# A change to a kernel

A Trainium2 kernel in raw Bass. Each change is traced through the code before it is run; then its result is given, and at the end why.

## The inputs

From the reference program:

~~~python
D_MODEL = 1024
BATCH = 1
SEQ = 256
DEPTH = 2
HEAD_DIM = 64
ATTN_Q_HEADS = 8
ATTN_KV_HEADS = 2
ATTN_GROUP = ATTN_Q_HEADS // ATTN_KV_HEADS
ATTN_WIDTH = ATTN_Q_HEADS * HEAD_DIM
ATTN_KV_WIDTH = ATTN_KV_HEADS * HEAD_DIM
WINDOW = 128
ATTN_BLOCK = 128
RWKV_HEADS = 8
RWKV_WIDTH = RWKV_HEADS * HEAD_DIM
DECAY_LORA = 64
ICLR_LORA = 64
GATE_LORA = 128
RWKV_SIZES = (RWKV_WIDTH, RWKV_WIDTH, RWKV_WIDTH, DECAY_LORA, ICLR_LORA, GATE_LORA)
RWKV_COLS = sum(RWKV_SIZES)
RWKV_LN_EPS = 64e-5
RET_HEADS = 8
RET_WIDTH = RET_HEADS * HEAD_DIM
RET_CHUNK = 128
ROPE_BASE = 10000.0
N_BRANCH = 3
IN_SIZES = (ATTN_WIDTH, ATTN_KV_WIDTH, ATTN_KV_WIDTH, RWKV_COLS,
            RET_WIDTH, RET_WIDTH, RET_WIDTH, RET_WIDTH, N_BRANCH * D_MODEL)
IN_WIDTH = sum(IN_SIZES)
D_FF = -((-8 * D_MODEL) // (3 * 256)) * 256
NORM_EPS = 1e-6
DEPTH_2 = 1
MIX_WIDTH = D_MODEL
MLSTM_WIDTH = MIX_WIDTH // 2
MLSTM_HEADS = 4
MLSTM_HEAD_DIM = MLSTM_WIDTH // MLSTM_HEADS
MLSTM_CHUNK = 128
def setup_inputs(seed=0):
    out = dict(first_inputs(seed))
    for name, value in second_inputs(seed + 1).items():
        if name != "x":
            out[name + "_2"] = value
    return out
def setup_inputs(seed=0):
    import zlib
    import numpy as np
    out = dict(_drawn_inputs(seed))
    spreads = {}
    factors = {'attn_q_norm_g': 8.0,
     'attn_k_norm_g': 8.0,
     'attn_sinks': 29.424,
     'rwkv_w2': 8.0,
     'rwkv_k_k': 7.343,
     'rwkv_k_a': 4.51,
     'rwkv_lnx_g': 4.644,
     'rwkv_lnx_b': 4.991,
     'b_ada_2': 2.696,
     'g_mix_2': 5.49,
     'conv_qk_b_2': 34.292,
     'mlstm_norm_g_2': 8.0,
     'conv_hy_b_2': 3.012,
     'hy_freq_2': 5.851,
     'hyena_norm_g_2': 8.0,
     'g_ffn_2': 5.645,
     'g_final_2': 8.007}
    for name, (base, spread) in spreads.items():
        noise = np.random.default_rng([zlib.crc32(name.encode()), seed]).standard_normal(out[name].shape)
        drawn = base * np.exp(spread * noise) if base else spread * noise
        out[name] = jnp.asarray(drawn.astype(out[name].dtype))
    for name, factor in factors.items():
        out[name] = (out[name] * factor).astype(out[name].dtype)
    return out
~~~

## The kernel

This version passes the check below. Parts that the changes do not touch are left out, as marked.

~~~python
import math
from contextlib import ExitStack
import numpy as np
import concourse.bass as bass
import concourse.mybir as mybir
from concourse.alu_op_type import AluOpType as ALU
F32 = mybir.dt.float32
U32 = mybir.dt.uint32
F32R = mybir.dt.float32r
ACT = mybir.ActivationFunctionType
AX = mybir.AxisListType.X
P = 128
T = 256
TT = T // P
D = 1024
KD = D // P
# ... lines 17 to 19 left out
HB = HEADS * HD // P
# ... lines 21 to 29 left out
B_AK, B_AV, B_R, B_K, B_V, B_LORA, B_GD, B_AQ, B_RQ, B_RK, B_RV, B_RG, B_GATE = (
    0, 1, 2, 6, 10, 14, 15, 16, 20, 24, 28, 32, 36)
RW_BLOCKS = 14
# ... lines 33 to 37 left out
LAYER_SLOTS, TWO_SLOTS, EXPERT_SLOTS = 45, 12, 12
START, TWO_BLOCKS = RING, 20
N_PROJ, N_ADA, N_MIX, N_OUT, N_FFN, N_DOWN = 30, 6, 12, 4, 22, 8
# ... lines 41 to 43 left out
Q_OUT = N_PROJ + N_ADA + 1 + N_MIX
Q_FFN = Q_OUT + N_OUT
Q_DOWN = Q_FFN + N_FFN
LAYER_BLOCKS = Q_DOWN + N_DOWN
S_ADA, S_MIX, S_OUT, S_FFN, S_DOWN = [15, 16, 17, 18, 20, 21], [19, 22, 23], 24, 26, 37
SLOT_DONE = [0] * LAYER_SLOTS
for _n in range(15):
    SLOT_DONE[_n] = 2 * _n + 2
for _s, _q in list(zip(S_ADA, Q_ADA)) + [(_s, _q[-1]) for _s, _q in zip(S_MIX, Q_MIX)]:
    SLOT_DONE[_s] = _q + 1
for _n in range(N_OUT // 2):
    SLOT_DONE[S_OUT + _n] = Q_OUT + 2 * _n + 2
for _n in range(N_FFN // 2):
# ... lines 57 to 63 stand in the diff
BASE_LEVEL, LEVELS = 5, 7
BLOCK = 1 << BASE_LEVEL
GROUPS = 2 * TT
SPLIT_A = 8
SPLIT = list(range(SPLIT_A)) + list(range(S_OUT, LAYER_SLOTS))
C_ID, C_ONES, C_BD, C_PERM, C_DUP, C_COS, C_SIN = 0, 128, 256, 384, 512, 768, 1024
C_LVL = 1280
C_GRAM = C_LVL + (LEVELS - BASE_LEVEL) * P
# ... lines 72 to 75 left out
C_N = C_HALF + 2
PL_G1, PL_G2, PL_QN, PL_KN, PL_MU, PL_W0, PL_A0, PL_KK, PL_KA, PL_RK, PL_LG, PL_LB, PL_SINK = (
    0, 8, 16, 17, 18, 32, 36, 40, 44, 48, 52, 56, 60)
PL_N = PL_SINK + 16
# ... lines 80 to 88 left out
def layer_constants():
# ... lines 90 to 103 left out
    for n in range(BASE_LEVEL, LEVELS):
        m = 1 << n
        at = C_LVL + (n - BASE_LEVEL) * P
        c[:, at:at + P] = (p // (2 * m) == f // (2 * m)) & (p // m % 2 == 0) & (f // m % 2 == 1)
# ... lines 108 to 154 left out
def pack_second(a):
    rows = lambda v: np.concatenate([v, np.zeros((P - v.shape[0],) + v.shape[1:], v.dtype)], axis=0)
    b = a["b_in_2"][0]
    bias = np.concatenate([b[:2048], b[2064:]])
    parts = [columns(a["g_mix_2"][0]), columns(a["g_ffn_2"][0]), columns(a["g_final_2"]), columns(bias),
# ... lines 160 to 164 left out
def build(nc, io):
    ctx = ExitStack()
    with ctx:
# ... lines 168 to 179 left out
        con = sb("con", [P, C_N])
        par = sb("par", [P, PL_N])
        lora = sb("lora", [P, 1024])
        proj = sb("proj", [P, 60, T])
# ... lines 184 to 189 left out
        bias = sb("bias", [P, 4])
# ... lines 191 to 226 left out
        GT, Y = w_(7168, HB, T), w_(8192, HB, T)
        GM = w_(9216, HEADS, 3 * P)
        SHIFT = w_(0, RW_BLOCKS, T)
# ... lines 230 to 242 left out
        XU_H, XU_L = rounded("xu_h", "tri", 0, [KD, T]), rounded("xu_l", "tri", KD * T, [KD, T])
        high_a, high_f = rounded("high_a", "proj", 28 * T, [2, SLOT]), rounded("high_f", "work", 8192, [2, SLOT])
        ring_low = rounded("ring_low", "ring", 0, [RING, SLOT])
        XH_A, XL_A = rounded("xh_a", "work", 9216, [KD, T]), rounded("xl_a", "work", 11264, [KD, T])
        XH_F, hT_low = rounded("xh_f", "work", 3072, [KD, T]), rounded("hT_low", "hT", 0, [KD, T])
        HID_H, HID_low = rounded("hid_h", "proj", 28 * T, [FB, T]), rounded("hid_low", "proj", 0, [FB, T])
        def width(n):
            return FB * P if n >= S_DOWN else SLOT
# ... lines 251 to 258 left out
        block_done = sem("block_done")
        const_loaded, par_loaded = sem("const_loaded"), sem("par_loaded")
        x_loaded, lora_loaded, con_loaded = sem("x_loaded"), sem("lora_loaded"), sem("con_loaded")
# ... lines 262 to 265 left out
        act_taken, dve_taken, silu_ready = sem("act_taken"), sem("dve_taken"), sem("silu_ready")
        high_ready, low_dve, low_pool, vec_order = sem("high_ready"), sem("low_dve"), sem("low_pool"), sem("vec_order")
# ... lines 268 to 278 left out
        layer_sems = range(z_ready.num, oc_ready.num + 1)
        assert sorted(s.num for s in L.values()) == list(layer_sems)
        def done(l, q):
            return START + LAYER_BLOCKS * l + q + 1
# ... lines 283 to 361 left out
        def second_sync(sp, load, by_rows):
            for n in range(TWO_SLOTS):
                if n < RING:
                    sp.wait_ge(block_done, BASE2 - (RING - 1 - n))
                else:
                    m = n - RING + 1
                    sp.wait_ge(block_done, BASE2 + (2 * m if m <= 8 else 16 + m - 8))
                s = n % RING
                if n < 8:
                    at, cols = IN2_ORDER[n]
# ... lines 372 to 374 left out
            sp.wait_ge(block_done, BASE2 + TWO_BLOCKS)
            with sp.Fori(0, EXPERTS) as e:
                for n in range(EXPERT_SLOTS):
                    sp.wait_ge(expert_slots, EXPERT_SLOTS * e + EXPERT_SLOTS + n - RING_E + 1)
                    sp.sem_inc(slot_freed, 1)
# ... lines 380 to 387 left out
            sp.wait_ge(h2_ready, 3)
            sp.dma_start(io["yT"].rearrange("(k p) t -> p k t", p=P), hT[:, :, :]).then_inc(out_done, 16)
            sp.wait_ge(out_done, 16)
        def second_pool(pool):
            pool.wait_ge(layer_go, LAYERS)
        def second_tensor(pe):
# ... lines 394 to 404 left out
            def product(q, weight, moving, kn, n_blocks=2, m=P, hyena_at=None):
# ... lines 406 to 415 left out
                mm.then_inc(block_done, 1)
# ... lines 417 to 457 left out
            def mlstm():
# ... lines 459 to 466 left out
                for d in range(2):
                    for t in range(TT):
                        at = 4 * (2 * d + t)
# ... lines 470 to 561 left out
            def experts():
# ... lines 563 to 568 left out
                pe.sem_inc(scattered, 1)
# ... lines 570 to 606 left out
            pe.sem_inc(expert_slots, EXPERT_SLOTS)
# ... lines 608 to 611 left out
        def second_scalar(act):
            na = nc.scalar
            def root(n):
                act.wait_ge(ss2, n)
                na.activation(STD2, PS[:, 2, 0:T], ACT.Sqrt, bias=epsc, scale=1.0 / D).then_inc(std2, 1)
            def four_roots(n):
                act.wait_ge(r_ss, n)
                na.activation(E2F.rearrange("p a b -> p (a b)"), banks(2, 2), ACT.Sqrt, bias=epsc, scale=1.0 / P).then_inc(r_std, 1)
            act.wait_ge(par_loaded, 16 * LAYERS)
            act.wait_ge(lora_loaded, 16 * LAYERS)
            act.dma_start(c2, io["constants_2"]).then_inc(two_loaded, 16)
            act.dma_start(wrt, io["router"]).then_inc(two_loaded, 16)
            act.dma_start(hyw1, io["hy_w1_2"][0]).then_inc(two_loaded, 16)
            act.dma_start(hyw2, io["hy_w2_2"][0]).then_inc(two_loaded, 16)
            act.dma_start(HYW3[0:64, :], io["hy_w3_2"][0]).then_inc(two_loaded, 16)
            act.dma_start(DELTA, io["hy_deltas_2"].partition_broadcast(P).rearrange("p o n -> p (o n)")).then_inc(two_loaded, 16)
            def proj_out(lo, hi):
                for q in range(lo, hi):
                    act.wait_ge(block_done, BASE2 + q + 1)
                    at = IN2_BLOCKS[q // 2]
                    for b in range(2):
                        if at is None:
                            n = 2 * (q % 2) + b
                            ins = na.activation(G4[0:H2, n, :], PS[0:H2, q % 2, T * b:T * (b + 1)], ACT.Identity,
                                                bias=p2[0:H2, P2_BG + n:P2_BG + n + 1])
                        else:
                            n = at + 2 * (q % 2) + b
                            ins = na.activation(proj[:, n, :], PS[:, q % 2, T * b:T * (b + 1)], ACT.Sigmoid if at == 12 else ACT.Identity,
                                                bias=p2[:, P2_BIN + n:P2_BIN + n + 1])
                    ins.then_inc(act2, 1)
# ... lines 642 to 647 left out
            def filter_spectra(lo, hi):
                for i in range(lo, hi):
                    o, s, kt = i // 4, i // 2 % 2, i % 2
                    act.wait_ge(kf_ready, i + 1)
                    na.activation(KF[:, kt, o, s, :], PS[:, 4 + i % 4, :], ACT.Copy).then_inc(kf_out, 1)
# ... lines 653 to 670 left out
            na.activation(LF[0:H2], LF[0:H2], ACT.Ln, bias=onec[0:H2, :]).then_inc(ln_rows, 1)
            act.wait_ge(m_tr, 1)
            for t in range(TT):
                na.activation(VT2[:, t, :], PS[:, 6 + t, :], ACT.Copy).then_inc(m_out, 1)
            proj_out(8, 9)
            act.wait_ge(m_tr, 2)
            na.activation(small[:, 0:16], PS[:, 5, 0:16], ACT.Copy).then_inc(m_out, 1)
            act.wait_ge(rows_ready, 2)
            na.activation(EMR[0:H2], EMR[0:H2], ACT.Exp, scale=-1.0).then_inc(em_rows, 1)
            for h in range(H2):
                act.wait_ge(m_em, h + 1)
                na.activation(EMS.rearrange("p a b -> p (a b)"), PS[:, 4, :], ACT.Copy).then_inc(m_emo, 1)
# ... lines 683 to 685 left out
            for o in range(2):
                act.wait_ge(z_tr, o + 1)
                for t in range(TT):
                    na.activation(ZTOK[:, t, :], PS[:, 6 + t, :], ACT.Copy).then_inc(z_out, 1)
# ... lines 690 to 693 left out
            for i in range(4):
                t, g = i // 2, i % 2
                act.wait_ge(tok2, i + 1)
                na.activation(tok_high[:, t, 512 * g:512 * (g + 1)], PS[:, 4 + i, :], ACT.Copy).then_inc(tok2_out, 1)
# ... lines 698 to 700 left out
            na.activation(IG.rearrange("p a b -> p (a b)"), PS[:, 2, 0:32], ACT.Copy).then_inc(ix_out, 1)
            for k in range(KD):
                act.wait_ge(xs_psum, k + 1)
                na.activation(XS[:, :, k, :], banks(4 + k % 4, 1, EXPERTS, CAP), ACT.Copy).then_inc(xs_out, 1)
            with act.Fori(0, EXPERTS) as e:
# ... lines 706 to 708 left out
                na.activation(HTE, PS[:, 4, :], ACT.Copy).then_inc(ht_out, 1)
            root(3)
        def second_vector(dve):
            nv = nc.vector
            count = [0]
            def link(ins):
                count[0] += 1
                ins.then_inc(vec2, 1)
                dve.wait_ge(vec2, count[0])
# ... lines 718 to 862 left out
            def low_tokens(lo, hi):
                for i in range(lo, hi):
                    t, c = i // 2, slice(512 * (i % 2), 512 * (i % 2) + 512)
                    dve.wait_ge(tok2_out, i + 1)
                    nv.tensor_tensor(tok_low[:, t, c], PS[:, 4 + i, :], tok_high[:, t, c].bitcast(F32), ALU.subtract).then_inc(tok2_low, 1)
            def route():
# ... lines 869 to 873 left out
                nv.tensor_tensor(LOG, lg, wide(m), ALU.subtract).then_inc(rt_max, 1)
# ... lines 875 to 927 left out
            for n in range(4):
                dve.wait_ge(block_done, BASE2 + 16 + n + 1)
# ... lines 930 to 946 left out
        def _(sp):
            def load(slot, pieces):
                for dst, src in pieces:
                    sp.dma_start(dst, src).then_inc(ring_full[slot], 16)
# ... lines 951 to 957 left out
            for l in range(LAYERS):
                for n in range(LAYER_SLOTS):
                    if n >= RING:
                        sp.wait_ge(block_done, START + LAYER_BLOCKS * l + SLOT_DONE[n - RING])
                    else:
                        sp.wait_ge(block_done, START + LAYER_BLOCKS * l - (RING - 1 - n))
                    sp.sem_inc(slot_freed, 1)
                    s = n % RING
                    if n in S_ADA:
# ... lines 967 to 972 stand in the diff
                        by_rows(io["w_out"][l][:, 512 * (n - S_OUT):512 * (n - S_OUT + 1)], s, 512)
                    elif n < S_DOWN:
                        c = 256 * (n - S_FFN)
                        load(s, [(ring[:, s, 2048 * g:2048 * (g + 1)].rearrange("p (k n) -> p k n", n=256),
                                  io[("w_ffn_gate", "w_ffn_up")[g]][l][:, c:c + 256].rearrange("(k p) n -> p k n", p=P))
                                 for g in range(2)])
                    else:
                        c = P * (n - S_DOWN)
                        by_rows(io["w_ffn_down"][l][:, c:c + P], s, P)
            second_sync(sp, load, by_rows)
        @block.gpsimd
        def _(pool):
            pool.memset(bias[:, 0:1], EPS).then_inc(bias_set, 1)
            pool.memset(bias[:, 1:2], LNX_EPS).then_inc(bias_set, 1)
            pool.memset(bias[:, 2:3], 1.0).then_inc(bias_set, 1)
            def low_parts(l, lo, hi):
                for j in range(lo, hi):
                    n = SPLIT[j]
                    c = slice(width(n) // 2, width(n))
                    w = ring[:, n % RING, c]
# ... lines 993 to 1004 stand in the diff
                low_parts(l, 5, SPLIT_A)
                pool.wait_ge(oa_out, 3)
                pool.memset(w_(9216, 3072), 0.0).then_inc(gm_zero, 1)
                cos = con[:, C_COS:C_COS + T].unsqueeze(1).broadcast_to([P, HB, T])
                for n, at in enumerate((B_RQ, B_RK)):
                    x = proj[:, at:at + HB, :]
                    pool.wait_ge(rot_ready, n + 1)
# ... lines 1012 to 1014 left out
                low_parts(l, SPLIT_A, SPLIT_A + 2)
                pool.wait_ge(layer_fin, 3 * (l + 1))
                pool.sem_clear(layer_sems)
                pool.sem_inc(layer_go, 1)
                low_parts(l, SPLIT_A + 2, len(SPLIT))
            second_pool(pool)
        @block.tensor
        def _(pe):
            nt = nc.tensor
            def taken(l, q):
                if q >= 2:
                    pe.wait_ge(act_taken if BY_ACT[q - 2] else dve_taken, taken_at(l, q - 2))
                elif l:
                    pe.wait_ge(dve_taken, taken_at(l - 1, LAYER_BLOCKS + q - 2))
            def ada(l, n):
# ... lines 1030 to 1036 left out
                mm.then_inc(block_done, 1)
            def ada_columns(l):
                taken(l, Q_COLS)
                pe.wait_ge(dve_taken, taken_at(l, Q_ADA[-1]))
                for b in range(4):
                    mm = nt.matmul(PS[:, bank(l, Q_COLS), N_ADA * b:N_ADA * (b + 1)], mod_rows[:, P * b:P * (b + 1)], con[:, C_SEL:C_SEL + N_ADA],
                                   start=True, stop=True)
                mm.then_inc(block_done, 1)
            def product(l, q, weight, moving, kn, n_blocks=2):
# ... lines 1046 to 1049 left out
                mm.then_inc(block_done, 1)
            def first_product(l, i, q, n, weight):
                j = SPLIT.index(n)
                m = 2 * l + i
                h, w = high(n), ring_low[:, n % RING, :]
                pe.wait_ge(high_ready, len(SPLIT) * l + j + 1)
                taken(l, q)
                for b in range(2):
                    out = PS[:, bank(l, q), T * b:T * (b + 1)]
                    for k in range(KD):
# ... lines 1060 to 1062 left out
                        nt.matmul(out, h[:, c:c + P], XU_H[:, k, :], start=(k == 0), stop=False)
                    if b == 0:
                        if m == 0:
                            pe.wait_ge(con_loaded, 16)
                        norm_sums(m, 0, KD)
                        pe.wait_ge(xu_low, KD * (m + 1))
                    for k in range(KD):
                        c = weight(b, k)
# ... lines 1071 to 1077 stand in the diff
                mm.then_inc(block_done, 1)
# ... lines 1079 to 1085 stand in the diff
                    out = PS[:, bank(l, q), T * b:T * (b + 1)]
                    for k in range(kn):
                        c = weight(b, k)
                        nt.matmul(out, h[:, c:c + P], high_x[:, k, :], start=(k == 0), stop=False)
                        nt.matmul(out, w[:, c:c + P], high_x[:, k, :], start=False, stop=False)
                    if b == 0 and low_at is not None:
                        pe.wait_ge(h_ready, low_at)
                    for k in range(kn):
                        c = weight(b, k)
                        mm = nt.matmul(out, h[:, c:c + P], low_x[:, k, :], start=False, stop=(k == kn - 1))
                mm.then_inc(block_done, 1)
# ... lines 1097 to 1105 left out
                    s, half = q // 2 % RING, q % 2
                    if half == 0:
                        pe.wait_ge(ring_full[s], full(l, q // 2))
                    product(l, q, lambda b, k: ring[:, s, 512 * k + P * (2 * half + b):512 * k + P * (2 * half + b + 1)],
                            lambda k: hT[:, k, :], KD)
            def split_project(l, lo, hi):
                for q in range(lo, hi):
# ... lines 1113 to 1124 stand in the diff
                mm.then_inc(signal, 1)
            def lora_products():
                pe.wait_ge(lora_in, 2)
                for b in range(HB):
                    mm = nt.matmul(PS[:, 2 + b // 2, T * (b % 2):T * (b % 2 + 1)], lora[0:64, P * b:P * (b + 1)],
                                   proj[0:64, B_LORA, :], start=True, stop=True)
                mm.then_inc(lora_done, 1)
                for b in range(HB):
                    mm = nt.matmul(PS[:, 4 + b // 2, T * (b % 2):T * (b % 2 + 1)], lora[64:128, P * b:P * (b + 1)],
                                   proj[64:128, B_LORA, :], start=True, stop=True)
# ... lines 1135 to 1139 left out
            def rwkv_prep():
# ... lines 1141 to 1144 left out
                for t in range(TT):
                    for b in range(HB):
                        mm = nt.transpose(PS[:, 4 + t, P * b:P * (b + 1)], proj[:, B_V + b, P * t:P * (t + 1)], ident)
# ... lines 1148 to 1176 left out
            def rwkv_grams(t):
                cols = slice(P * t, P * (t + 1))
# ... lines 1179 to 1253 left out
            def attention(l):
# ... lines 1255 to 1270 left out
                for r, (t, heads) in enumerate(ROUNDS):
# ... lines 1272 to 1274 left out
                    for n, h in enumerate(heads):
                        at = n * w
# ... lines 1277 to 1329 left out
            def mix(l, br, lo, hi):
                src, at, ready = ((proj, B_AQ, oa_out), (Y, 0, ob_ready), (proj, B_RQ, oc_ready))[br]
# ... lines 1332 to 1335 left out
                for i in range(lo, hi):
                    product(l, Q_MIX[br][i], lambda b, k: ring[:, s, D * k + P * (2 * i + b):D * k + P * (2 * i + b + 1)],
                            lambda k: src[:, at + k, :], HB)
            def out(l):
                pe.wait_ge(h_ready, 6 * l + 3)
                for n in range(2):
                    for i in range(2):
                        split_product(l, Q_OUT + 2 * n + i, S_OUT + n, lambda b, k: 512 * k + P * (2 * i + b), XH_F, hT_low, KD)
            def ffn(l):
                for n in range(N_FFN // 2):
                    for g in range(2):
                        q, w = Q_FFN + 2 * n + g, lambda b, k: 2048 * g + 256 * k + P * b
                        if n + g == 0:
                            first_product(l, 1, q, S_FFN, w)
                        elif n == 0:
                            split_product(l, q, S_FFN, w, XU_H, XU_L, KD)
                        else:
                            if n == 1 and g == 0:
                                pe.wait_ge(h_ready, 6 * l + 4)
                            split_product(l, q, S_FFN + n, w, XH_F, hT_low, KD, low_at=6 * l + 5 if n == 1 and g == 0 else None)
                pe.wait_ge(h_ready, 6 * l + 6)
                for n in range(N_DOWN):
                    split_product(l, Q_DOWN + n, S_DOWN + n, lambda b, k: P * k, HID_H, HID_low, FB, 1)
            pe.sem_inc(block_done, START)
            for l in range(LAYERS):
# ... lines 1361 to 1385 left out
                pe.sem_inc(layer_fin, 1)
                out(l)
                ffn(l)
            pe.wait_ge(dve_taken, taken_at(LAYERS - 1, LAYER_BLOCKS - 1))
# ... lines 1390 to 1392 left out
        def _(act):
            na = nc.scalar
            def proj_out(l, lo, hi):
                for q in range(lo, hi):
                    act.wait_ge(block_done, done(l, q))
                    f = ACT.Copy
                    if 2 * q >= B_GATE:
                        f = ACT.Sigmoid
                    elif 2 * q >= B_RG:
                        f = ACT.Silu
                    na.activation(proj[:, 2 * q:2 * q + 2, :].rearrange("p a b -> p (a b)"), PS[:, bank(l, q), :], f).then_inc(act_taken, 1)
            def high_weights(l, *slots):
                for n in slots:
                    act.wait_ge(ring_full[n % RING], full(l, n))
                    if n in (1, 2):
                        act.wait_ge(block_done, done(l, -1))
                    elif n - 2 in SPLIT:
                        act.wait_ge(block_done, done(l, SLOT_DONE[n - 2] - 1))
                    w = slice(0, width(n))
                    na.activation(high(n)[:, w], ring[:, n % RING, w], ACT.Copy).then_inc(high_ready, 1)
            def norm_root(m):
# ... lines 1414 to 1420 stand in the diff
                for n, (dst, col) in enumerate(((X1, PL_W0), (AT, PL_A0))):
                    act.wait_ge(lora_done, n + 1)
                    for b in range(HB):
                        na.activation(dst[:, b, :], PS[:, 2 + 2 * n + b // 2, T * (b % 2):T * (b % 2 + 1)], ACT.Sigmoid,
                                      bias=par[:, col + b:col + b + 1]).then_inc(lora_out, 1)
                act.wait_ge(lora_done, 3)
                for n in range(2):
                    na.activation(GT[:, 2 * n:2 * n + 2, :].rearrange("p a b -> p (a b)"), PS[:, 6 + n, :], ACT.Copy).then_inc(lora_out, 1)
            def rwkv_prep():
# ... lines 1430 to 1432 left out
                for t in range(TT):
                    na.activation(VTOK[:, t, :], PS[:, 4 + t, :], ACT.Copy).then_inc(tok_out, 1)
# ... lines 1435 to 1441 left out
            def rwkv_decayed():
                act.wait_ge(tok_ready, 2)
                for n in range(2):
                    na.activation(BKT[:, n, :], PS[:, 6 + n, :], ACT.Copy).then_inc(tok_out, 1)
            def rwkv_blocks_transposed(t):
                act.wait_ge(tq_ready, t + 1)
                for n in range(2):
                    g = 2 * t + n
                    na.activation(Q0[:, 4 * g:4 * g + 4, :].rearrange("p a b -> p (a b)"), PS[:, 6 + n, :], ACT.Copy).then_inc(q0_ready, 1)
            def rwkv_chunk(t):
                act.wait_ge(rhs_ready, t + 1)
                for odd in range(2):
                    na.activation(RHS[:, odd::2, :], banks(6 + odd, 1, HB, HD), ACT.Copy).then_inc(rhs_out, 1)
                act.wait_ge(u_ready, t + 1)
                na.activation(U[:, :, :].rearrange("p a b -> p (a b)"), PS[:, 2, :], ACT.Copy).then_inc(u_out, 1)
                act.wait_ge(y_ready, t + 1)
                na.activation(Y[:, :, P * t:P * (t + 1)], banks(3, 1, HB, P), ACT.Copy).then_inc(y_out, 1)
            def rwkv_norm():
                act.wait_ge(y_ready, 2)
                act.dma_start(w_(9216, HEADS * 3 * P), io["decay"]).then_inc(dec_loaded, 16)
                act.wait_ge(ln_ss, 2)
                na.activation(X2[:, :, :].rearrange("p a b -> p (a b)"), banks(6, 2), ACT.Sqrt, bias=lnxc, scale=1.0 / HD).then_inc(ln_std, 1)
            def attention(l):
                act.wait_ge(att_ss, 2)
                na.activation(ATS[:, 0:HB, :].rearrange("p a b -> p (a b)"), banks(2, 2), ACT.Sqrt, bias=epsc, scale=1.0 / HD).then_inc(att_std, 1)
                na.activation(ATS[:, HB, :], PS[:, 4, 0:T], ACT.Sqrt, bias=epsc, scale=1.0 / HD).then_inc(att_std, 1)
                act.wait_ge(att_tr, 1)
                na.activation(VATT[:, :, :].rearrange("p a b -> p (a b)"), PS[:, 6, 0:T], ACT.Copy).then_inc(att_kv, 1)
                proj_out(l, 20, 22)
                act.wait_ge(att_tr, 2)
                na.activation(KDUP[:, :, :].rearrange("p a b -> p (a b)"), PS[:, 5, :], ACT.Copy).then_inc(att_kv, 1)
                for r, (t, heads) in enumerate(ROUNDS):
# ... lines 1474 to 1476 left out
                    proj_out(l, *BESIDE_SOFTMAX[r])
                    act.wait_ge(pt_ready, r + 1)
                    na.activation(PT[:, :, :].rearrange("p a b -> p (a b)"), banks(6, 2), ACT.Copy).then_inc(pt_out, 1)
                    proj_out(l, *BESIDE_COPY[r])
                    act.wait_ge(oa_ready, r + 1)
                    b0, b1 = (0, 4) if t == 0 else (2 * (r - 1), 2 * r)
                    na.activation(proj[:, B_AQ + b0:B_AQ + b1, P * t:P * (t + 1)],
                                  PS[:, 4, P * b0:P * b1].rearrange("p (a b) -> p a b", b=P), ACT.Copy).then_inc(oa_out, 1)
            def retention():
                act.wait_ge(vr_ready, 1)
                for t in range(TT):
                    na.activation(VRET[:, t, :], PS[:, 6 + t, :], ACT.Copy).then_inc(vr_out, 1)
                act.wait_ge(oc_psum, 1)
                na.activation(proj[:, B_RQ:B_RQ + HB, :].rearrange("p a b -> p (a b)"), banks(6, 2), ACT.Copy).then_inc(oc_out, 1)
                act.wait_ge(oc_ss, 1)
                na.activation(XR[:, :, :].rearrange("p a b -> p (a b)"), banks(2, 2), ACT.Sqrt, bias=epsc, scale=1.0 / HD).then_inc(oc_std, 1)
            def ffn(l):
                for n in range(N_FFN // 2):
                    if n == 0:
                        act.wait_ge(dve_taken, taken_at(l, Q_FFN))
                        na.activation(SILU[:, 0, :], SILU[:, 0, :], ACT.Silu).then_inc(silu_ready, 1)
                    else:
                        act.wait_ge(block_done, done(l, Q_FFN + 2 * n))
                        if n >= 2:
                            act.wait_ge(dve_taken, taken_at(l, Q_FFN + 2 * n - 3))
                        na.activation(SILU[:, n % 2, :], PS[:, bank(l, Q_FFN), :], ACT.Silu).then_inc(act_taken, 1)
                    high_weights(l, S_FFN + 2 + n)
                    if n == 1 and l + 1 < LAYERS:
                        act.wait_ge(h_ready, 6 * l + 4)
                        act.dma_start(par[:, :], io["layer_params"][l + 1]).then_inc(par_loaded, 16)
                        act.dma_start(lora[:, :], io["layer_lora"][l + 1]).then_inc(lora_loaded, 16)
# ... lines 1508 to 1525 stand in the diff
                proj_out(l, 6, 7)
                high_weights(l, 5)
                proj_out(l, 7, 9)
                if l:
                    act.wait_ge(layer_go, l)
                lora_inputs()
                proj_out(l, 9, 10)
                high_weights(l, 6)
                proj_out(l, 10, 11)
                lora_outputs()
                proj_out(l, 11, 12)
                rwkv_prep()
                high_weights(l, 7)
                proj_out(l, 12, 14)
                rwkv_exponentials()
                proj_out(l, 14, 18)
                rwkv_decayed()
                proj_out(l, 18, 20)
                attention(l)
                proj_out(l, 29, 30)
# ... lines 1546 to 1551 left out
                act.wait_ge(block_done, done(l, Q_MIX[1][-1]))
                act.wait_ge(oc_ready, 1)
                act.sem_inc(layer_fin, 1)
# ... lines 1555 to 1559 left out
            act.wait_ge(dve_taken, taken_at(LAYERS - 1, LAYER_BLOCKS - 1))
            act.wait_ge(layer_go, LAYERS)
            second_scalar(act)
        @block.vector
        def _(dve):
            nv = nc.vector
            count = [0]
            def link(ins):
                count[0] += 1
# ... lines 1569 to 1575 stand in the diff
            def high_part(h, x):
                return nv.tensor_copy(h, x)
            def low_part(low, x, h):
                return nv.tensor_tensor(low, x, h.bitcast(F32), ALU.subtract)
            def square(n):
                x = slice(2 * n, 2 * n + 2)
                nv.tensor_tensor(SQ[:, x, :], xT[:, x, :], xT[:, x, :], ALU.mult).then_inc(sq_ready, 1)
            def unscaled_high(k, gain):
                nv.tensor_scalar(XU_H[:, k, :], xT[:, k, :], par[:, gain + k:gain + k + 1], None, ALU.mult).then_inc(xu_high, 1)
            def unscaled_low(m, k, gain):
                dve.wait_ge(xu_high, KD * m + k + 1)
                nv.scalar_tensor_tensor(XU_L[:, k, :], xT[:, k, :], par[:, gain + k:gain + k + 1], XU_H[:, k, :].bitcast(F32),
                                        ALU.mult, ALU.subtract).then_inc(xu_low, 1)
# ... lines 1589 to 1592 left out
            rstd_wide = RSTD.unsqueeze(1).broadcast_to([P, 2, T])
            def norm(gain, high_x, low_x, ready):
                for k in range(KD):
                    ins = nv.scalar_tensor_tensor(hT[:, k, :], xT[:, k, :], par[:, gain + k:gain + k + 1], RSTD, ALU.mult, ALU.mult)
                link(ins)
                high_part(high_x[:, :, :], hT[:, :, :]).then_inc(h_ready, 1)
                dve.wait_ge(h_ready, ready)
                low_part(low_x[:, :, :], hT[:, :, :], high_x[:, :, :]).then_inc(h_ready, 1)
# ... lines 1601 to 1619 stand in the diff
                nv.tensor_tensor(X3, KK, KK, ALU.mult).then_inc(kk_sq, 1)
                low_weights(l, 6)
                dve.wait_ge(lora_out, 8)
                for b in range(HB):
                    for t in range(TT):
                        c = slice(P * t, P * (t + 1))
                        ins = nv.tensor_tensor_scan(X2[:, b, c], ones, X1[:, b, c], 0.0, ALU.mult, ALU.add)
                link(ins)
# ... lines 1628 to 1631 left out
                nv.tensor_tensor(x2c, x2c, mid.unsqueeze(2).broadcast_to([P, 8, P]), ALU.subtract).then_inc(cum_ready, 1)
                dve.wait_ge(cum_ready, 1)
                nv.tensor_tensor(X1, X2, X1, ALU.subtract).then_inc(cum_ready, 1)
                low_weights(l, 7)
# ... lines 1636 to 1639 left out
                for b in range(HB):
                    ins = nv.tensor_scalar(Y[:, b, :], AT[:, b, :], -1.0, par[:, PL_KA + b:PL_KA + b + 1], ALU.add, ALU.mult)
# ... lines 1642 to 1651 left out
                for b in range(HB):
                    ins = nv.scalar_tensor_tensor(Y[:, b, :], r[:, b, :], par[:, PL_RK + b:PL_RK + b + 1], k[:, b, :], ALU.mult, ALU.mult)
                ins.then_inc(bonus_in, 1)
            def rwkv_triangles(t):
                mask = con[:, C_GRAM:C_GRAM + P].bitcast(U32).unsqueeze(1).broadcast_to([P, 4, P])
# ... lines 1657 to 1660 left out
            def diagonal_blocks():
                dve.wait_ge(l_taken, GROUPS)
                for n in range(P // BLOCK):
                    c = slice(BLOCK * n, BLOCK * (n + 1))
# ... lines 1665 to 1667 left out
                for n in range(2):
                    ins = nv.tensor_copy(XB.rearrange("p i c -> p (i c)")[:, BLOCK // 2 * n:BLOCK // 2 * n + (BLOCK + 1) * (BLOCK // 2 - 1) + 1:BLOCK + 1],
                                         con[:, C_HALF + n:C_HALF + n + 1].broadcast_to([P, BLOCK // 2]))
# ... lines 1671 to 1679 left out
            def solved_blocks():
                dve.wait_ge(q1_zero, 1)
                for n in range(P // BLOCK):
                    c = slice(BLOCK * n, BLOCK * (n + 1))
                    ins = nv.transpose(Q1[c, :, c].rearrange("p u (c h) -> p c h u", h=2), XB[c, :, :].rearrange("p i c -> p c i"))
                ins.then_inc(q1_ready, 1)
            def rwkv_grams(t):
# ... lines 1687 to 1690 left out
                mask = con[:, C_GRAM + P:C_GRAM + 4 * P].bitcast(U32)
# ... lines 1692 to 1694 left out
            def ada_rows(l, n):
                dve.wait_ge(block_done, done(l, Q_ADA[n]))
                rows = PS[:, bank(l, Q_ADA[n]), :]
                if n == 0:
                    nv.tensor_copy(mod_rows[:, :], rows).then_inc(dve_taken, 1)
                else:
                    dve.wait_ge(dve_taken, taken_at(l, Q_ADA[n] - 1))
                    nv.tensor_tensor(mod_rows[:, :], rows, mod_rows[:, :], ALU.add).then_inc(dve_taken, 1)
            def ada_columns(l):
                dve.wait_ge(block_done, done(l, Q_COLS))
                m = MOD2[:, l, :, :]
                nv.tensor_tensor(m, PS[:, bank(l, Q_COLS), 0:4 * N_ADA].rearrange("p (n b) -> p n b", b=N_ADA), m, ALU.add).then_inc(dve_taken, 1)
            def rwkv_levels(l):
                for lev in range(BASE_LEVEL, LEVELS):
                    at = C_LVL + P * (lev - BASE_LEVEL)
                    lm = con[:, at:at + P].unsqueeze(1).broadcast_to([P, 4, P])
# ... lines 1711 to 1734 left out
            def attention(l):
                q, kk = proj[:, B_AQ:B_AQ + HB, :], proj[:, B_AK, :]
                dve.wait_ge(act_taken, taken_at(l, 9))
                dve.wait_ge(block_done, done(l, 2 * SPLIT_A - 1))
# ... lines 1739 to 1755 left out
                nv.scalar_tensor_tensor(q, q, par[:, PL_QN:PL_QN + 1], ATS[:, 0:HB, :], ALU.mult, ALU.mult).then_inc(att_qk, 1)
                nv.scalar_tensor_tensor(kk, kk, par[:, PL_KN:PL_KN + 1], ATS[:, HB, :], ALU.mult, ALU.mult).then_inc(att_qk, 1)
                solve(0, 8)
                at = 0
                for rnd, (t, heads) in enumerate(ROUNDS):
# ... lines 1761 to 1773 left out
                    nv.tensor_tensor(SK[:, 0:n], sink, MM[:, 0:n], ALU.subtract).then_inc(sc_max, 1)
# ... lines 1775 to 1785 left out
            def rwkv_norm_and_retention(l):
# ... lines 1787 to 1790 left out
                sin = con[:, C_SIN:C_SIN + T].unsqueeze(1).broadcast_to([P, HB, T])
                dve.wait_ge(act_taken, taken_at(l, 17))
                for n, at in enumerate((B_RQ, B_RK)):
                    x = proj[:, at:at + HB, :]
# ... lines 1795 to 1818 left out
            def mix(l, br, lo, hi):
                for i in range(lo, hi):
# ... lines 1821 to 1823 left out
                    dve.wait_ge(block_done, done(l, q))
                    ps = banks(bank(l, q), 1, 2, T)
                    if br == 0:
                        nv.tensor_tensor(out, ps, gate, ALU.mult).then_inc(dve_taken, 1)
                    else:
                        link(nv.tensor_tensor(gate, ps, gate, ALU.mult))
                        if i == 0:
                            dve.wait_ge(dve_taken, taken_at(l, q - 1))
                        nv.tensor_tensor(out, out, gate, ALU.add).then_inc(dve_taken, 1)
                    if br == 2:
                        dve.wait_ge(dve_taken, taken_at(l, q))
# ... lines 1835 to 1839 left out
                        if i in (0, 3):
                            low_weights(l, S_OUT + i // 3)
            def residual(l, q0, n, blocks, next_slots, m, gain):
                for i in range(n):
                    dve.wait_ge(block_done, done(l, q0 + i))
                    x = xT[:, blocks * i:blocks * (i + 1), :]
                    nv.tensor_tensor(x, x, banks(bank(l, q0 + i), 1, blocks, T), ALU.add).then_inc(dve_taken, 1)
                    dve.wait_ge(dve_taken, taken_at(l, q0 + i))
                    if gain is not None:
                        for k in range(blocks * i, blocks * (i + 1)):
                            unscaled_high(k, gain)
                        if blocks == 2 or i % 2:
                            square(blocks * i // 2)
                        for k in range(blocks * i, blocks * (i + 1)):
                            unscaled_low(m, k, gain)
                    if i in next_slots:
                        low_weights(*next_slots[i])
            def ffn(l):
                for n in range(N_FFN // 2):
                    x, h = HID[:, 2 * n:2 * n + 2, :], HID_H[:, 2 * n:2 * n + 2, :]
                    silu = SILU[:, n % 2, :].rearrange("p (a b) -> p a b", b=T)
                    dve.wait_ge(block_done, done(l, Q_FFN + 2 * n + 1))
                    if n == 0:
                        nv.tensor_tensor(x, banks(bank(l, Q_FFN + 1), 1, 2, T), rstd_wide, ALU.mult).then_inc(dve_taken, 1)
                        dve.wait_ge(dve_taken, taken_at(l, Q_FFN + 1))
                        dve.wait_ge(silu_ready, l + 1)
                        link(nv.tensor_tensor(x, x, silu, ALU.mult))
                    else:
                        dve.wait_ge(act_taken, taken_at(l, Q_FFN + 2 * n))
                        nv.tensor_tensor(x, banks(bank(l, Q_FFN + 1), 1, 2, T), silu, ALU.mult).then_inc(dve_taken, 1)
                        dve.wait_ge(dve_taken, taken_at(l, Q_FFN + 2 * n + 1))
# ... lines 1871 to 1874 left out
                    low_weights(l, S_FFN + 2 + n)
# ... lines 1876 to 1882 left out
                unscaled_low(0, i, PL_G1)
            low_weights(0, 0)
            dve.wait_ge(con_loaded, 16)
            dve.wait_ge(const_loaded, 2 * 16)
            dve.wait_ge(bias_set, 3)
            for l in range(LAYERS):
                low_weights(l, 1)
# ... lines 1890 to 1901 stand in the diff
                rwkv_chunk(l, 1)
                rwkv_norm_and_retention(l)
                dve.sem_inc(layer_fin, 1)
                mix(l, 2, 0, 4)
                residual(l, Q_OUT, N_OUT, 2, {1: (l, S_FFN)}, 2 * l + 1, PL_G2)
                low_weights(l, S_FFN + 1)
                norm_scale(2 * l + 1)
                dve.wait_ge(block_done, done(l, Q_FFN))
                nv.tensor_tensor(SILU[:, 0, :].rearrange("p (a b) -> p a b", b=T), banks(bank(l, Q_FFN), 1, 2, T), rstd_wide, ALU.mult)\
                    .then_inc(dve_taken, 1)
# ... lines 1912 to 1918 left out
                residual(l, Q_DOWN, N_DOWN, 1, after, 2 * (l + 1), PL_G1 if l + 1 < LAYERS else None)
            dve.wait_ge(dve_taken, taken_at(LAYERS - 1, LAYER_BLOCKS - 1))
# ... lines 1921 to 1924 left out
def kernel(**inputs):
# ... lines 1926 to 1929 left out
    blocks = lambda m: np.ascontiguousarray(m.reshape(KD, P, -1).transpose(1, 0, 2))
    one_more = lambda layers: np.stack(layers + [np.zeros_like(layers[0])])
    arrays["xT"] = blocks(a["x"][0].T)
# ... lines 1933 to 1936 left out
    arrays["router"] = blocks(a["w_router_2"][0])
# ... lines 1938 to 1940 left out
    arrays["constants"], arrays["decay"] = layer_constants()
    arrays["constants_2"] = second_constants()
    nc = bacc.Bacc("TRN2", target_bir_lowering=False, num_devices=1, dynamic_dma_scratch_size=1024)
    io = {}
    for n, v in arrays.items():
        v = arrays[n] = np.ascontiguousarray(v)
        io[n] = nc.dram_tensor(f"in_{n}", v.shape, mybir.dt.from_np(v.dtype), kind="ExternalInput").ap()
    io["yT"] = nc.dram_tensor("out_yT", (D, T), F32, kind="ExternalOutput").ap()
    build(nc, io)
    r = run_bass_kernel_spmd(nc, [{f"in_{n}": v for n, v in arrays.items()}], core_ids=[0])
    return np.ascontiguousarray(r.results[0]["out_yT"].T)[None]
~~~

## The check

Each version is built for the chip and then run in the instruction-level simulator with its race detector on. The run must end, and the outputs must be finite and agree with the reference within bounds. A version can fail by a data race, a semaphore race, a deadlock, NaN or inf, wrong values, a read of memory that it has not written, or a refusal by the build. The simulator fills memory that was never written with NaN and refuses most reads of bytes that still belong to an earlier tile.

## Change 1, to the kernel above

~~~diff
--- before.py
+++ after.py
@@ -57,7 +57,8 @@
     SLOT_DONE[S_FFN + _n] = Q_FFN + 2 * _n + 2
 for _n in range(N_DOWN):
     SLOT_DONE[S_DOWN + _n] = Q_DOWN + _n + 1
-BY_ACT = [2 <= q < N_PROJ or (Q_FFN < q < Q_DOWN and (q - Q_FFN) % 2 == 0) for q in range(LAYER_BLOCKS)]
+UNSCALED = 3
+BY_ACT = [UNSCALED <= q < N_PROJ or (Q_FFN < q < Q_DOWN and (q - Q_FFN) % 2 == 0) for q in range(LAYER_BLOCKS)]
 def taken_at(l, q):
     per_layer = sum(b == BY_ACT[q] for b in BY_ACT)
     return per_layer * l + sum(b == BY_ACT[q] for b in BY_ACT[:q + 1])
@@ -967,6 +968,8 @@
                         by_rows(io["w_ada_2"][0].rearrange("d (l n) -> l d n", l=LAYERS)[l][:, 512 * S_ADA.index(n):512 * S_ADA.index(n) + 512], s, 512)
                     elif n < N_PROJ // 2:
                         by_rows(io["w_in"][l][:, IN_ORDER[n]:IN_ORDER[n] + 512], s, 512)
+                        if l + n == 0:
+                            sp.dma_start(con[:, :], io["constants"]).then_inc(con_loaded, 16)
                     elif n < S_OUT:
                         by_rows(io[("w_attn_o", "w_rwkv_o", "w_ret_o")[S_MIX.index(n)]][l], s, D)
                     elif n < S_FFN:
@@ -993,12 +996,10 @@
                     pool.wait_ge(high_ready, len(SPLIT) * l + j + 1)
                     pool.tensor_tensor(ring_low[:, n % RING, c], w, high(n)[:, c].bitcast(F32), ALU.subtract).then_inc(low_pool, 1)
             for l in range(LAYERS):
-                if l == 0:
-                    pool.sem_inc(low_pool, 1)
-                low_parts(l, 0 if l else 1, 3)
+                low_parts(l, 1, 3)
                 if l:
                     pool.wait_ge(layer_go, l)
-                pool.wait_ge(block_done, done(l, 1))
+                pool.wait_ge(block_done, done(l, UNSCALED - 1))
                 pool.memset(LM, 0.0).then_inc(lm_zero, 1)
                 low_parts(l, 3, 5)
                 pool.memset(Q1, 0.0).then_inc(q1_zero, 1)
@@ -1071,7 +1072,8 @@
                         nt.matmul(out, h[:, c:c + P], XU_L[:, k, :], start=False, stop=False)
                     if b == 0:
                         pe.wait_ge(low_dve, len(SPLIT) * l + j + 1)
-                        pe.wait_ge(low_pool, len(SPLIT) * l + j + 1)
+                        if j:
+                            pe.wait_ge(low_pool, (len(SPLIT) - 1) * l + j)
                     for k in range(KD):
                         c = weight(b, k)
                         mm = nt.matmul(out, w[:, c:c + P], XU_H[:, k, :], start=False, stop=(k == KD - 1))
@@ -1079,7 +1081,8 @@
             def split_product(l, q, n, weight, high_x, low_x, kn, n_blocks=2, low_at=None):
                 j = SPLIT.index(n)
                 pe.wait_ge(low_dve, len(SPLIT) * l + j + 1)
-                pe.wait_ge(low_pool, len(SPLIT) * l + j + 1)
+                if j:
+                    pe.wait_ge(low_pool, (len(SPLIT) - 1) * l + j)
                 taken(l, q)
                 h, w = high(n), ring_low[:, n % RING, :]
                 for b in range(n_blocks):
@@ -1113,12 +1116,12 @@
                     w = lambda b, k: 512 * k + P * (2 * (q % 2) + b)
                     if q == 0:
                         first_product(l, 0, q, 0, w)
-                    elif q == 1:
-                        split_product(l, q, 0, w, XU_H, XU_L, KD)
+                    elif q < UNSCALED:
+                        split_product(l, q, q // 2, w, XU_H, XU_L, KD)
                     else:
-                        if q == 2:
+                        if q == UNSCALED:
                             pe.wait_ge(h_ready, 6 * l + 1)
-                        split_product(l, q, q // 2, w, XH_A, XL_A, KD, low_at=6 * l + 2 if q == 2 else None)
+                        split_product(l, q, q // 2, w, XH_A, XL_A, KD, low_at=6 * l + 2 if q == UNSCALED else None)
             def head_sums(bank, src, signal):
                 for n in range(2):
                     mm = nt.matmul(PS[:, bank + n, :], bd, src[:, 2 * n:2 * n + 2, :].rearrange("p a b -> p (a b)"), start=True, stop=True)
@@ -1414,7 +1417,7 @@
                 act.wait_ge(ss_ready, m + 1)
                 na.activation(STD, PS[:, 2, 0:T], ACT.Sqrt, bias=epsc, scale=1.0 / D).then_inc(std_ready, 1)
             def lora_inputs():
-                act.wait_ge(z_ready, 1)
+                act.wait_ge(z_ready, 4)
                 na.activation(proj[0:64, B_LORA, :], proj[0:64, B_LORA, :], ACT.Tanh).then_inc(lora_in, 1)
                 na.activation(proj[:, B_GD, :], proj[:, B_GD, :], ACT.Sigmoid).then_inc(lora_in, 1)
             def lora_outputs():
@@ -1508,18 +1511,18 @@
                 high_weights(l, *range(S_DOWN + 2, LAYER_SLOTS))
             act.dma_start(xT[:, :, :], io["xT"]).then_inc(x_loaded, 16)
             act.dma_start(par[:, :], io["layer_params"][0]).then_inc(par_loaded, 16)
-            act.dma_start(con[:, :], io["constants"]).then_inc(con_loaded, 16)
             act.dma_start(lora[:, :], io["layer_lora"][0]).then_inc(lora_loaded, 16)
             act.dma_start(cond[:, :, :], io["cond"]).then_inc(const_loaded, 16)
             act.dma_start(mod[:, :], io["ada_bias"]).then_inc(const_loaded, 16)
             act.dma_start(p2, io["params_2"]).then_inc(two_loaded, 16)
             act.wait_ge(bias_set, 3)
+            na.activation(bias[:, 3:4], bias[:, 2:3], ACT.Copy)
             high_weights(0, 0)
             for l in range(LAYERS):
                 high_weights(l, 1)
                 norm_root(2 * l)
                 high_weights(l, 2)
-                proj_out(l, 2, 4)
+                proj_out(l, UNSCALED, 4)
                 high_weights(l, 3)
                 proj_out(l, 4, 6)
                 high_weights(l, 4)
@@ -1569,7 +1572,7 @@
                 ins.then_inc(vec_order, 1)
                 dve.wait_ge(vec_order, count[0])
             def low_weights(l, n):
-                c = slice(0, width(n) // 2 if l or n else width(n))
+                c = slice(0, width(n) // 2 if n else width(n))
                 w = ring[:, n % RING, c]
                 dve.wait_ge(high_ready, len(SPLIT) * l + SPLIT.index(n) + 1)
                 nv.tensor_tensor(ring_low[:, n % RING, c], w, high(n)[:, c].bitcast(F32), ALU.subtract).then_inc(low_dve, 1)
@@ -1601,19 +1604,20 @@
             def scaled_tile(l, q):
                 dve.wait_ge(block_done, done(l, q))
                 nv.tensor_tensor(proj[:, 2 * q:2 * q + 2, :], banks(bank(l, q), 1, 2, T), rstd_wide, ALU.mult).then_inc(dve_taken, 1)
-            def rwkv_mix(l):
-                dve.wait_ge(dve_taken, taken_at(l, 1))
-                dve.wait_ge(act_taken, taken_at(l, 7))
-                raw = proj[:, B_R:B_R + RW_BLOCKS, :]
-                nv.tensor_tensor(SHIFT[:, :, 1:T], raw[:, :, 0:T - 1], raw[:, :, 1:T], ALU.subtract)
-                link(nv.tensor_scalar(SHIFT[:, :, 0:1], raw[:, :, 0:1], -1.0, None, ALU.mult))
-                for b in range(RW_BLOCKS):
-                    ins = nv.scalar_tensor_tensor(raw[:, b, :], SHIFT[:, b, :], par[:, PL_MU + b:PL_MU + b + 1], raw[:, b, :],
-                                                  ALU.mult, ALU.add)
+            def token_shift(l, at, blocks):
+                q = (at + blocks - 1) // 2
+                dve.wait_ge(dve_taken, taken_at(l, UNSCALED - 1))
+                dve.wait_ge(act_taken, taken_at(l, q))
+                raw, shift = proj[:, at:at + blocks, :], SHIFT[:, at - B_R:at - B_R + blocks, :]
+                nv.tensor_tensor(shift[:, :, 1:T], raw[:, :, 0:T - 1], raw[:, :, 1:T], ALU.subtract)
+                link(nv.tensor_scalar(shift[:, :, 0:1], raw[:, :, 0:1], -1.0, None, ALU.mult))
+                for b in range(blocks):
+                    ins = nv.scalar_tensor_tensor(raw[:, b, :], shift[:, b, :], par[:, PL_MU + at - B_R + b:PL_MU + at - B_R + b + 1],
+                                                  raw[:, b, :], ALU.mult, ALU.add)
                 ins.then_inc(z_ready, 1)
             r, k, v = (proj[:, b:b + HB, :] for b in (B_R, B_K, B_V))
             def rwkv_prep(l):
-                dve.wait_ge(z_ready, 1)
+                dve.wait_ge(z_ready, 4)
                 for b in range(HB):
                     ins = nv.tensor_scalar(KK[:, b, :], k[:, b, :], par[:, PL_KK + b:PL_KK + b + 1], None, ALU.mult)
                 link(ins)
@@ -1890,12 +1894,18 @@
                 norm_scale(2 * l)
                 scaled_tile(l, 0)
                 norm(PL_G1, XH_A, XL_A, 6 * l + 1)
-                scaled_tile(l, 1)
-                for n in range(2, 6):
-                    low_weights(l, n)
+                for q in range(1, UNSCALED):
+                    scaled_tile(l, q)
+                low_weights(l, 2)
+                low_weights(l, 3)
                 if l:
                     dve.wait_ge(layer_go, l)
-                rwkv_mix(l)
+                token_shift(l, B_R, HB)
+                low_weights(l, 4)
+                token_shift(l, B_K, HB)
+                low_weights(l, 5)
+                token_shift(l, B_V, HB)
+                token_shift(l, B_LORA, 2)
                 rwkv_prep(l)
                 attention(l)
                 rwkv_chunk(l, 0)
~~~

### Trace

1. The diff, in order.
- `UNSCALED = 3` and `BY_ACT`: block q=2 moves from ACT to DVE, which alters every `taken_at` count on `act_taken` and `dve_taken`.
- SP: the `con` DMA is issued after the slot 0 load, on `con_loaded`.
- Pool: the `low_pool` dummy increment and part j=0 go. The LM memset waits for block 2.
- PE `first_product` and `split_product`: `low_pool` targets become `(len(SPLIT) - 1) * l + j`, skipped for j=0.
- PE `split_project`: q=2 uses XU_H and XU_L. The `h_ready` wait moves to q=3.
- ACT: `z_ready` target 4, `con` DMA removed, a copy into `bias[:, 3:4]`, `proj_out(l, UNSCALED, 4)`.
- DVE: `low_weights` takes all of slot 0 in each layer. `rwkv_mix` becomes four `token_shift` calls interleaved with `low_weights` 4 and 5. `scaled_tile` also runs for q=2.

2. Constants con. Does every reader wait? DVE has `dve.wait_ge(con_loaded, 16)`, and PE has the same wait for m=0 before `norm_sums`. The printed early ACT work (`high_weights(0, 0)`, `norm_root`) takes its bias from `bias`, not from `con`. The condition `l + n == 0` holds once, so the total is 16. Nothing wrong is visible here.

3. `low_pool` counts. `SPLIT` has 8 + (45 - 24) = 29 entries. Pool now makes 28 parts per layer, j=1..28.
- l=0, j=1: target 1, the first increment.
- l=0, j=28: target 28.
- l=1, j=1: target 29, and the increment is the 29th.
The DVE side stays at 29 per layer: low_dve target 29*l + j + 1. For j=0, DVE writes `slice(0, width(n))` for either l, so both halves have a writer.

4. Could DVE overwrite the half of `ring_low` slot 0 that PE still reads at the layer boundary? From the SP wait, START + 83l - (RING-1) precedes the reload of slot 0. The path then goes through `ring_full[slot]`, ACT's `high_ready` and DVE's wait in `low_weights`. LAYER_BLOCKS is 30+6+1+12+4+22+8 = 83. RING is on a left-out line, but the SP wait pairs layer slot n with the ring slot freed before it, as for every other slot. The PE reads have completed by then. Closed by `dve.wait_ge(high_ready, ...)`.

5. XU_H and XU_L live until block 2. They sit at the start of `tri`. Pool waits `block_done, done(l, UNSCALED - 1)` before the LM memset, and DVE passes `scaled_tile(l, 2)`, which waits for block 2, before later work. PE needs for q=2: `high_ready` through low_dve j=1, given by `low_weights(l, 1)` at the top of the DVE loop; low_pool j=1, given by `low_parts(l, 1, 3)`; and block 0 taken, given by `scaled_tile(l, 0)`. For q=3 it needs `h_ready` 6l+1, which `norm` supplies before `scaled_tile(l, 1)`. No cycle here.

6. The added ACT copy reads `bias[:, 2:3]` after `bias_set` 3 and writes column 3 of a [P, 4] buffer. It is in bounds, and no printed line reads column 3.

7. `token_shift` coverage. B_R=2, B_K=6, B_V=10, B_LORA=14.
- R: blocks 2..5, q = (2+4-1)//2 = 2.
- K: blocks 6..9, q = 4.
- V: blocks 10..13, q = 6.
- LORA: blocks 14, 15, q = 7.
The last projection tile of each is right. PL_MU offsets are 0, 4, 8, 12, and the SHIFT parts are disjoint. `z_ready` rises to 4, matching the two printed waits. Any further wait on it in `rwkv_prep` of PE or ACT is left out.

8. What does `dve.wait_ge(act_taken, taken_at(l, q))` wait for when q=2? `taken_at` counts entries of the same kind as `BY_ACT[q]`. `BY_ACT[2]` is now False, so it returns a DVE count but is compared with `act_taken`. The counts per layer are:
- True: q=3..29 is 27, plus even offsets 2..20 in the FFN, 10, making 37.
- False: 83 - 37 = 46.
So `taken_at(0, 2)` = 3 and `taken_at(1, 2)` = 46 + 3 = 49.

9. Layer 0, target 3. `act_taken` reaches 3 after q=3, 4, 5. These need slots 1 and 2; `low_weights(l, 2)` has been issued, and Pool has parts 1 and 2. ACT does `proj_out(l, 3, 4)`, then `high_weights(l, 3)`, then `proj_out(l, 4, 6)`. DVE's `low_weights(l, 3)` before the shift needs high_ready 4, which needs slot 1 done (q=3). All of it is reachable. The wait is stronger than needed but ends. The rows of R themselves are covered by `dve_taken` at `taken_at(0, 2)` = 3.

10. Is there a layer 1? `w_ada_2` is split over `l=LAYERS`, `layer_go` counts layers, and DEPTH = 2. The LAYERS line is left out, but `io["layer_params"][l + 1]` under `l + 1 < LAYERS` and DEPTH = 2 indicate two.

11. Layer 1, target 49. ACT ends layer 0 with 37, the value PE's own `taken` targets presuppose. It needs 12 more, q=3..14 of layer 1. Following PE: q=3 (slot 1), q=4, 5 (slot 2) and q=6, 7 (slot 3) can go, so `act_taken` rises to 37 + 5 = 42. For q=8, slot 4, PE executes `pe.wait_ge(low_dve, len(SPLIT) * l + j + 1)` = 29 + 5 = 34. DVE has supplied slots 0..3, which is 33. The 34th comes from `low_weights(l, 4)`, which stands after `token_shift(l, B_R, HB)` in the DVE stream.

12. Can anything else lift the count? ACT is in `proj_out(l, 7, 9)`, waiting for `block_done` of q=8. Pool's parts raise only `low_pool`. Each printed `act_taken` increment in ACT belongs to a block PE must finish first. So DVE waits for 49, PE for low_dve 34, and ACT for block 8: a closed cycle with no dependence on timing.

13. Other calls in layer 1: K gives 37+2 = 39, V 41 and LORA 42, all of ACT's kind and correct. Only the R call mixes kinds. `rwkv_mix` used q=7 for its single `act_taken` wait, which was of ACT's kind.

14. Weighing. The low-part split, the XU lifetime and the `con` move close. A stale `z_ready` wait on a left-out line is possible but unseen. The certain fault is the `act_taken` wait with a DVE count: harmless in layer 0 and unreachable in layer 1. The expected result is a hang in layer 1, with DVE at the first `token_shift`.

Verdict before the run: it deadlocks (chance of passing: 4 in 100).

### Result

The version deadlocked.

~~~text
DeadlockException: Deadlock detected!
simulate(): machine quiescent with 21 timeline(s) still parked — deadlock:
  core 0 I-10407: parked on SemWait { wait: SyncWait { sync_type: semaphore, id: 123, ant_name: Some("act_taken"), wait_mode: sem_ge_imm, wait_value: Some(49), wait_reg: None }, receive_overhead_ns: 7 }
  core 0 I-277: parked on SemWait { wait: SyncWait { sync_type: semaphore, id: 106, ant_name: Some("block_done"), wait_mode: sem_ge_imm, wait_value: Some(96), wait_reg: None }, receive_overhead_ns: 0 }
  core 0 I-4807: parked on SemWait { wait: SyncWait { sync_type: semaphore, id: 127, ant_name: Some("low_dve"), wait_mode: sem_ge_imm, wait_value: Some(34), wait_reg: None }, receive_overhead_ns: 12 }
  core 0 I-671: parked on SemWait { wait: SyncWait { sync_type: semaphore, id: 126, ant_name: Some("high_ready"), wait_mode: sem_ge_imm, wait_value: Some(36), wait_reg: None }, receive_overhead_ns: 35 }
[cut]
~~~

## Trying a fix

Steps 8, 11 and 12 found it: DVE parks on `act_taken` 49, a count of DVE's own kind; PE parks on `low_dve` 34, which DVE raises later. A repair needs `act_taken` only for tiles ACT copied; the `dve_taken` wait covers R. The message is cut.

~~~diff
--- before.py
+++ after.py
@@ -1608,5 +1608,6 @@
                 q = (at + blocks - 1) // 2
                 dve.wait_ge(dve_taken, taken_at(l, UNSCALED - 1))
-                dve.wait_ge(act_taken, taken_at(l, q))
+                if BY_ACT[q]:
+                    dve.wait_ge(act_taken, taken_at(l, q))
                 raw, shift = proj[:, at:at + blocks, :], SHIFT[:, at - B_R:at - B_R + blocks, :]
                 nv.tensor_tensor(shift[:, :, 1:T], raw[:, :, 0:T - 1], raw[:, :, 1:T], ALU.subtract)
~~~

R uses tiles 1 and 2, both written by `scaled_tile` and covered by the kept `dve_taken` wait, so `low_weights(1, 4)` no longer depends on block 8. K, V and LORA keep valid ACT counts. The R shift now runs earlier, so a left-out reader of the start of `work` could race, and a left-out `z_ready` wait could be stale. Both look unlikely, since lora products already follow `z_ready` 4. Chance of passing: 85 in 100.

The patched version passed the check.

The pass confirms that both layers end without the mixed-kind wait; the patched version was not run on a chip. The patch cures the fault and gives up no part of the change, since R keeps its `dve_taken` wait and the other three calls keep theirs on `act_taken`. The forecast's "unlikely" for a reader of `work` and a stale `z_ready` wait guessed at left-out lines; the check reported neither. No other printed place needs the same mend.

## Why change 1 failed

A `taken_at` count belongs only to the semaphore that the block's own engine increments. The rule comes from `b == BY_ACT[q]` in `taken_at`, and `taken` on PE keeps it by choosing between `act_taken` and `dve_taken`. Before the change `rwkv_mix` had one wait on `act_taken`, with q=7, an ACT block. The cycle lies in the program's own semaphores, so a chip would hang too (not run).

The trace in hindsight. The verdict before the run was right. Step 8 decided it, and steps 11 and 12 closed the cycle. Step 1 goes too far in one detail: not every `taken_at` count changes, since `taken_at(0, 0)` stays 1 and `taken_at(0, 1)` stays 2. Step 10 took two layers from DEPTH, since the LAYERS line is left out; the run's hang at the layer 1 target confirms a layer 1. Step 4 rested partly on the unprinted RING, and step 7 left the unprinted `z_ready` waits open. The patched version keeps the `low_pool` counts, the XU lifetime, the moved `con` load and the four `z_ready` increments, and the check raises nothing against them. The trace named no certain second fault, and none showed.

To carry over. When a change moves a block from one engine's count to another's, recompute every wait whose target comes from that block and check that the semaphore is the one its new engine increments. Do this in the second layer too, where the two per-layer totals differ.
